# A change to a kernel

A Trainium2 kernel in raw Bass. Each change is traced through the code before it is run; then its result is given, and at the end why.

## The inputs

From the reference program:

~~~python
D_MODEL = 1024
BATCH = 1
SEQ = 256
DEPTH = 2
SSD_HEADS = 16
SSD_HEAD_DIM = 64
SSD_INNER = SSD_HEADS * SSD_HEAD_DIM
SSD_GROUPS = 2
SSD_STATE = 128
SSD_CONV = 4
SSD_CHUNK = 128
SSD_CONV_CH = SSD_INNER + 2 * SSD_GROUPS * SSD_STATE
DT_MIN = 1e-3
DT_MAX = 1e-1
SGU_WIDTH = 1024
SGU_GROUPS = 8
SGU_GROUP_DIM = SGU_WIDTH // SGU_GROUPS
SGU_CHUNK = 128
MLA_HEADS = 16
MLA_Q_RANK = 256
MLA_KV_RANK = 128
MLA_NOPE = 64
MLA_ROPE = 32
MLA_V = 64
MLA_QK = MLA_NOPE + MLA_ROPE
MLA_WIDTH = MLA_HEADS * MLA_V
ATTN_BLOCK = 128
ROPE_BASE = 10000.0
N_BRANCH = 3
IN_SSD = 2 * SSD_INNER + 2 * SSD_GROUPS * SSD_STATE + SSD_HEADS
IN_SGU = 2 * SGU_WIDTH
IN_MLA = MLA_Q_RANK + MLA_KV_RANK + MLA_ROPE
IN_GATE = N_BRANCH * D_MODEL
N_IN = IN_SSD + IN_SGU + IN_MLA + IN_GATE
FFN_DENSE = 2816
N_EXPERTS = 8
TOP_K = 2
FFN_EXPERT = 3584
N_DENSE = (DEPTH + 1) // 2
N_MOE = DEPTH // 2
EPS = 1e-6
LN_EPS = 1e-5
kernel_name = 'hybrid_ssd_sgu_mla_moe_block'
~~~

The reference program's inputs, by name, type and shape:

~~~text
x: float32 [1, 256, 1024]
mix_norm_g: float32 [2, 1024]
w_in: float32 [2, 1024, 8112]
conv_w: float32 [2, 4, 1536]
conv_b: float32 [2, 1536]
dt_bias: float32 [2, 16]
a_log: float32 [2, 16]
d_skip: float32 [2, 16]
ssd_norm_g: float32 [2, 1024]
sgu_ln_g: float32 [2, 1024]
sgu_ln_b: float32 [2, 1024]
sgu_w: float32 [2, 8, 128, 128]
sgu_b: float32 [2, 8, 128]
q_norm_g: float32 [2, 256]
w_uq: float32 [2, 256, 1536]
kv_norm_g: float32 [2, 128]
w_ukv: float32 [2, 128, 2048]
q_head_g: float32 [2, 96]
k_head_g: float32 [2, 96]
w_br_ssd: float32 [2, 1024, 1024]
w_br_sgu: float32 [2, 1024, 1024]
w_br_mla: float32 [2, 1024, 1024]
w_out: float32 [2, 1024, 1024]
ffn_norm_g: float32 [2, 1024]
ffn_w_gate: float32 [1, 1024, 2816]
ffn_w_up: float32 [1, 1024, 2816]
ffn_w_down: float32 [1, 2816, 1024]
router_w: float32 [1, 1024, 8]
moe_w_gate: float32 [1, 8, 1024, 3584]
moe_w_up: float32 [1, 8, 1024, 3584]
moe_w_down: float32 [1, 8, 3584, 1024]
~~~

## The kernel

This version passes the check below. Parts that the changes do not touch are left out, as marked.

~~~python
from contextlib import ExitStack
import concourse.bass as bass
from concourse import mybir
ALU = mybir.AluOpType
ACT = mybir.ActivationFunctionType
F32 = mybir.dt.float32
I32 = mybir.dt.int32
F32R = mybir.dt.float32r
AX = mybir.AxisListType
P = 128
NT = 2
D = 1024
KD = D // P
DEPTH = 2
HEADS = 16
HD = 64
QK = 96
NOPE = 64
# ... lines 19 to 24 left out
N = 512
# ... lines 26 to 28 left out
EXPERTS = 8
MAX_ITEMS = 11
ITEM_SLOTS = 16
# ... lines 32 to 47 left out
N_CONST = _at
# ... lines 49 to 79 left out
    for kind, i in attention_order():
# ... lines 81 to 93 left out
        for panel, first in CLAIMED_BEFORE.items():
# ... lines 95 to 100 left out
    bank, turn = {}, 0
# ... lines 102 to 142 left out
    for kind, i in attention_order():
# ... lines 144 to 168 left out
MOE_PANELS = [(c, N) for c in range(0, FFN_EXPERT, N)]
# ... lines 170 to 176 left out
AHEAD = 4
# ... lines 178 to 185 left out
        name, last = job[:-1], job[-1]
# ... lines 187 to 205 left out
    for c, (use, r) in enumerate(MIXER_PIECES):
# ... lines 207 to 217 left out
class Split:
    def __init__(self, widths):
# ... lines 220 to 225 left out
        self.at = {x: u for u, x in enumerate(self.order)}
        self.pieces = []
        self.first = []
        for u, (kind, i) in enumerate(self.order):
            self.first.append(len(self.pieces))
            step = D if kind == "down" else KD // 4 * widths[i]
            total = (widths[i] // P if kind == "down" else KD) * (D if kind == "down" else widths[i])
# ... lines 233 to 236 left out
DENSE = Split([w for _, w in DENSE_PANELS])
MOE = Split([w for _, w in MOE_PANELS])
# ... lines 239 to 242 left out
SCATTER_BANKS = (6, 7, 1, 3)
# ... lines 244 to 255 left out
DENSE_ADDS = {"panel_done": len(DENSE.order), "piece_used": len(DENSE.pieces) - len(DENSE.order),
# ... lines 257 to 260 left out
class Chain:
    def __init__(self, eng, sem):
        self.eng, self.sem, self.n = eng, sem, 0
    def mark(self, ins):
        self.n += 1
        ins.then_inc(self.sem, 1)
    def sync(self):
        self.eng.wait_ge(self.sem, self.n)
    def link(self, ins):
        self.mark(ins)
        self.sync()
def hybrid_trunk(nc, A, out):
    with ExitStack() as ctx:
        def sb(name, shape, dt=F32):
            return ctx.enter_context(nc.sbuf_tensor(name, shape, dt))
        x = sb("x", [P, NT, D])
        rows_of = sb("rows_of", [P, EXPERTS, 2], I32)
        hT = sb("hT", [P, KD, NT * P])
        hT_base = nc.sbuf_base - 4 * KD * NT * P
        slot_words = sb("slot_words", [P, 48])
        const = sb("const", [P, N_CONST])
        vec = sb("vec", [P, P])
        cols = sb("cols", [P, N_ROWS])
        heads_b = sb("heads_b", [P, 3, HEADS])
        gain_b = sb("gain_b", [P, 2, QK])
# ... lines 286 to 293 stand in the diff
        sb("arena", [P, free])
        arena_base = nc.sbuf_base - 4 * free
        ps = ctx.enter_context(nc.psum_tensor("ps", [P, 8, N], F32))
# ... lines 297 to 299 left out
        def piece(at, *shape):
            n = 1
            for s in shape:
                n *= s
            assert at + n <= free, (at, n, free)
            n_pieces[0] += 1
            v = nc.alloc_sbuf_tensor_at(f"piece{n_pieces[0]}", [P] + list(shape), F32, offset=arena_base + 4 * at)[:]
            return v, at + -(-n // 8) * 8
        slots = [piece(s * SLOT, SLOT)[0] for s in range(MOE_RING)]
        at = RING * SLOT
# ... lines 310 to 312 left out
        kT, _ = piece(at, HEADS, NT * P)
        xin, at = piece(at, 2, 2, NT * P + TAPS - 1)
        xc, at = piece(at, CONV_CHUNKS, NT * P)
        qT, _ = piece(at, HEADS, NT * P)
        xh, at = piece(at, NT, D)
        tmp, _ = piece(at_conv + KD * NT * P, HEADS * QK)
        key_sq, _ = piece(at_conv + KD * NT * P, NT * HEADS * NOPE)
        xs, at = piece(at, NT, D)
        o, _ = piece(at, NT, D)
        q, at = piece(at, NT, HEADS * QK)
        at += 48
        at_k = at
        k, at = piece(at, NT, HEADS * QK)
        v, at = piece(at, NT, HEADS, HD)
        prob, _ = piece(at, 2, N)
        probT, _ = piece(at + 2 * N, 2, N)
        lat, _ = piece(at, NT, LAT_DT)
        sgu_wT, _ = piece(at, 8, P)
        mt, at = piece(at, 4, N)
        xn, _ = piece(at, NT, D)
        u, at = piece(at, NT, D)
        vs, at = piece(at, NT, D)
        sgu_raw, _ = piece(at, 8, P)
        cbm, _ = piece(at + 8 * P, 4, P)
        at_yT = at
        yT, at = piece(at, KD, NT * P)
        latT, _ = piece(at, 3, NT * P)
        b_tok, _ = piece(at + 3 * NT * P, 2, P)
        gate, at = piece(at, NT, N)
        prev, _ = piece(at, 2, N)
        xd, _ = piece(at + 2 * N, D)
        merged, at = piece(at, NT, D)
        at_mixer_hi = at
        assert at + MIXER_HI_SLOTS * D <= free
        at = MOE_RING * SLOT
        fn, at = piece(at, NT, D)
        at_sg = at
        sg, at = piece(at, NT, N)
        at_h = at
        h, at = piece(at, NT, N)
        at_xg = at
        xg, at = piece(at, KD, P)
        at_y = at
        rows_, at = piece(at, D)
        pick, at = piece(at, NT, P)
        wpick, at = piece(at, NT, P)
        at_place = at
        at += NT * P
        items, at = piece(at, 8, ITEM_SLOTS * EXPERTS)
        pos_item, at = piece(at, NT, ITEM_SLOTS)
        route, at = piece(at, 12, NT, EXPERTS)
# ... lines 364 to 376 left out
        ssd_hi = over("ssd_hi", arena_base, at_conv, [KD, NT * P])
        yT_hi = over("yT_hi", arena_base, at_k, [KD, NT * P])
        hid_hi = over("hid_hi", arena_base, at, [NT, N])
        hid_lo = over("hid_lo", arena_base, at + NT * N, [NT, N])
        at += 2 * NT * N
        xg_hi = over("xg_hi", arena_base, at, [KD, P])
# ... lines 383 to 389 stand in the diff
            s_at[0] += n
            assert s_at[0] <= 512
            return small[:, s_at[0] - n:s_at[0]]
        def by(ap, **kw):
            (n1, s1), = [(a, b) for a, b in kw.items()]
            return ap.rearrange(f"p (a {n1}) -> p a {n1}", **{n1: s1})
# ... lines 396 to 400 left out
        adt = by(tiny(32), h=HEADS)
# ... lines 402 to 413 left out
        nmx = by(tiny(8), h=4)
        rsum = by(tiny(32), h=HEADS)
        rinv = by(tiny(32), h=HEADS)
        bn = tiny(24).rearrange("p (a b c) -> p a b c", a=NT, b=2)
        mv = by(tiny(4), h=2)
        lrs = tiny(2)
# ... lines 420 to 428 stand in the diff
        def cst(name, n):
            return const[:, CONST[name]:CONST[name] + n]
        ident = cst("ident", P)
        tri = cst("tri", P)
        before = cst("before", P)
        slot_no = cst("slot", P)
# ... lines 435 to 437 left out
        def col(name, i, n=1):
            return cols[:, ROWS[name] + i:ROWS[name] + i + n]
        def spread(ap, n):
            return ap.unsqueeze(2).to_broadcast([ap.shape[0], ap.shape[1], n])
        def repeat(ap, n):
            return ap.unsqueeze(1).to_broadcast([ap.shape[0], n, ap.shape[1]])
        def sem(name):
            return ctx.enter_context(nc.semaphore(name))
        const_in = sem("const_in")
        setup_done = sem("setup_done")
# ... lines 448 to 470 left out
        dve_steps = local("dve_steps")
        small_in = local("small_in")
        dt_in = local("dt_in")
        S = {name: local(name) for name in (
# ... lines 475 to 479 left out
            "prob_made", "o_made", "var_made", "vroot_made", "v_normed", "fsquared", "fmean_made",
            "frooted", "frs_made", "fn_made", "sg_made", "h_made", "t_full", "hid_hi_made", "hid_made",
# ... lines 482 to 488 stand in the diff
        bank_uses = [sum(bank_of(name) == b for name in JOBS) for b in range(8)]
        splitters = {}
# ... lines 491 to 520 left out
        def take(eng, name):
            keep_ahead(eng, name)
            job_done(eng, name)
            return ps[:, bank_of(name)]
        def give(name, ins):
            ins.then_inc(bank_free[bank_of(name)], 1)
# ... lines 527 to 533 left out
        def split_pieces(eng, split, done_, upto, slot_of, one_piece, wait_full):
            while done_[0] < min(upto, len(split.pieces)):
                c = done_[0]
                u, at_, n, last = split.pieces[c]
# ... lines 538 to 544 left out
                wait_panel(eng, split, "down", i - (1 if tiles == 2 else 2), past, before)
# ... lines 546 to 549 left out
        def hi_free(eng, split, c, past, before):
            c += past * len(split.pieces)
            if c >= HI_SLOTS:
# ... lines 553 to 555 left out
                if last:
                    eng.wait_ge(S["panel_done"], before["panel_done"] + u + 1)
                else:
                    eng.wait_ge(S["piece_used"], before["piece_used"] + c - HI_SLOTS + 1 - u)
# ... lines 560 to 576 left out
        block = ctx.enter_context(nc.Block())
        @block.sync
# ... lines 579 to 585 stand in the diff
                    name, src, c, width = PANELS[use]
                    s, n = use % RING, use // RING
                    kc = chunks_of.get(src, KD)
                    sp.wait_ge(ring_used[s], L * LAYER_FILLS[s] + n + 1)
# ... lines 590 to 597 left out
                sp.wait_ge(vec_used, L + 1)
                for name, src, n in (("mix", "mix_norm_g", 8), ("ffn", "ffn_norm_g", 8), ("conv_b", "conv_b", 12),
                                     ("ssd", "ssd_norm_g", 8), ("q", "q_norm_g", 2), ("kv", "kv_norm_g", 1),
                                     ("ln_g", "sgu_ln_g", 8), ("ln_b", "sgu_ln_b", 8)):
                    sp.dma_start(vec[ROWS[name]:ROWS[name] + n, :],
                                 A[src][one, :].rearrange("a (r c) -> (a r) c", c=P)).then_inc(vec_in, 16)
                for name, src in (("q_head", "q_head_g"), ("k_head", "k_head_g")):
                    sp.dma_start(vec[ROWS[name]:ROWS[name] + 1, 0:QK], A[src][one, :]).then_inc(vec_in, 16)
                sp.dma_start(vec[ROWS["conv_w"]:ROWS["conv_w"] + 48, :],
                             A["conv_w"][one].rearrange("a k (r c) -> (a k r) c", c=P)).then_inc(vec_in, 16)
# ... lines 608 to 645 left out
            for e in range(EXPERTS):
                for u in range(len(MOE.order)):
                    s, n = moe_slot(u), u // MOE_RING
                    if e == 0 and n == 0 and s in SLOT_FREE_AFTER:
                        sp.wait_ge(bank_full, (DEPTH - 1) * len(JOBS) + JOB[SLOT_FREE_AFTER[s]] + 1)
                    sp.wait_ge(ring_used[s], e * ITEM_USES + uses0[s] + n + 1)
                    moe_panel(u, slice(e, e + 1))
            sp.wait_ge(routed, 1)
            n_items = sp.value_load(item_tab[0:1, ITEM_SLOTS:ITEM_SLOTS + 1], min_val=EXPERTS, max_val=MAX_ITEMS)
            with sp.Fori(STRAIGHT, n_items) as i:
                with sp.If(i < n_items - 1):
                    e2 = sp.value_load(item_tab[0:1, bass.ds(i + 1, 1)], min_val=0, max_val=EXPERTS - 1)
                    for u in range(len(MOE.order)):
                        s, n = moe_slot(u), u // MOE_RING
                        sp.wait_ge(ring_used[s], (i + 1) * ITEM_USES + (uses0[s] + n + 1))
                        moe_panel(u, bass.ds(e2, 1))
            for half in range(2):
                for t in range(NT):
                    sp.wait_ge(finished, 2 * half + t + 1)
                    cs_ = slice(half * N, (half + 1) * N)
                    sp.dma_start(out[0, t * P:(t + 1) * P, cs_], x[:, t, cs_]).then_inc(stored, 16)
            sp.wait_ge(stored, 64)
        @block.gpsimd
# ... lines 669 to 675 stand in the diff
                pool.sem_inc(ring_used[s], 1)
            pool.sem_inc(vec_used, 1)
# ... lines 678 to 685 left out
            for e in range(STRAIGHT):
                if e:
                    pool.wait_ge(S["slots_made"], e)
# ... lines 689 to 691 left out
                pool.wait_ge(S["slots_made"], e + 2)
# ... lines 693 to 708 left out
        def _(pe):
# ... lines 710 to 718 left out
            def stay_awake(n, a, b):
                for _ in range(n):
                    pe.matmul(ps[:, b], a[:, 0:P], a[:, 0:N], start=True, stop=True)
# ... lines 722 to 738 left out
            def htile(kk, t):
                return hT[:, kk, t * P:(t + 1) * P]
# ... lines 741 to 743 left out
            def ffn(split, tiles, slot_of, lhs, acc, before, before_turn=None, before_down=None, past=0, in_first=None,
                    turn_late=True):
                n_panels = len(split.widths)
                panels_past, pieces_past = past * len(split.order), past * len(split.pieces)
                hidden_past = past * n_panels
                def turn_hidden(i):
                    pe.wait_ge(S["h_made"], before["h_made"] + hidden_past + i + 1)
                    for t in range(tiles):
                        for j in range(split.widths[i] // P):
                            last = pe.transpose(ps[:, 2 + t, j * P:(j + 1) * P], h[:, t, j * P:(j + 1) * P], ident)
                    last.then_inc(S["t_full"], 1)
                for c, (u, at_, n, ends) in enumerate(split.pieces):
# ... lines 756 to 766 left out
                    for t in range(tiles):
# ... lines 768 to 778 left out
                        else:
                            b = ps[:, (0 if kind == "gate" else 2) + t, 0:width]
                            for j in range(n // width):
                                kk = at_ // width + j
                                a_hi, a_lo = lhs(kk, t)
                                cs_ = slice(j * width, (j + 1) * width)
                                pe.matmul(b, a_hi, hi[:, cs_], start=(kk == 0), stop=False)
                                pe.matmul(b, a_hi, lo[:, cs_], start=False, stop=False)
                                last = pe.matmul(b, a_lo, hi[:, cs_], start=False, stop=(kk == KD - 1))
                    last.then_inc(S["panel_done" if ends else "piece_used"], 1)
                    if at_ == 0:
# ... lines 790 to 795 stand in the diff
                        unreleased.append((s, S["panel_done"], before["panel_done"] + panels_past + u + 1))
                        if kind == "up" and i == 0:
                            if before_turn:
                                before_turn()
                            if not turn_late:
# ... lines 801 to 807 stand in the diff
            pe.wait_ge(setup_done, 4)
            for L in range(DEPTH):
# ... lines 810 to 826 left out
                def project(name, lhs, upto=4, between=None):
                    s, _, width = panel(name)
                    banks = [bank(f"{name}{t}") for t in range(NT)]
                    def quarters(first, end):
                        for r in range(first, end):
                            hi, lo = split_piece()
                            for t in range(NT):
                                b = banks[t][:, 0:width]
                                for j in range(2):
                                    kk = 2 * r + j
# ... lines 837 to 906 left out
                passed(pe, "adt_made", 1)
                b = bank("cs")
# ... lines 909 to 915 stand in the diff
                    passed(pe, "lat_normed", t + 1)
                    turn_over(f"latT{t}", [lat[:, t, c * P:(c + 1) * P] for c in range(3)])
# ... lines 918 to 1070 left out
                if L < 1:
# ... lines 1072 to 1077 left out
                    ffn(DENSE, NT, dense_slot, hsplit, lambda t, half: ps[:, 4 + 2 * t + half], NOTHING,
                        in_first=second_half)
                    release()
# ... lines 1081 to 1103 stand in the diff
                    for t in range(NT):
                        last = pe.matmul(ps[:, 6 + c // 4, c % 4 * P:(c % 4 + 1) * P], fn[:, t, c * P:(c + 1) * P],
                                         pick[:, t, :], start=(t == 0), stop=(t == NT - 1))
                    if c % 4 == 3:
                        last.then_inc(S["gathered"], 1)
            def scatter(copied, placed):
                if placed:
                    pe.wait_ge(S["wpickT_made"], placed)
                for j in range(4):
                    half, t = j // 2, j % 2
                    if t == 0:
                        pe.wait_ge(S["y_copied"], copied - 1 + half)
                    pe.matmul(ps[:, SCATTER_BANKS[j]], place_T[:, t, :], y_hi[:, half * N:(half + 1) * N],
                              start=True, stop=False)
                    pe.matmul(ps[:, SCATTER_BANKS[j]], place_T[:, t, :], y_lo[half][:],
                              start=False, stop=True).then_inc(S["scattered"], 1)
# ... lines 1120 to 1124 left out
            def find_rows(e):
                pe.wait_ge(S["table_made"], 1)
                pe.wait_ge(S["picked"], e + 1)
                if e:
                    pe.wait_ge(S["slots_made"], e)
                for t in range(NT):
                    last = pe.matmul(ps[:, 3, 0:3], pick[:, t, :], found_by[:, e, t, :], start=(t == 0), stop=(t == NT - 1))
                last.then_inc(S["indexed"], 1)
            def turn_rows(e):
                pe.wait_ge(rows_in, 16 * e)
                for c in range(KD):
                    last = pe.transpose(ps[:, 6 + c // 4, c % 4 * P:(c % 4 + 1) * P], rows_[:, c * P:(c + 1) * P], ident)
                    if c % 4 == 3:
                        last.then_inc(S["gathered"], 1)
            def straight_block(e):
# ... lines 1140 to 1148 stand in the diff
                        pe.wait_ge(S["y_hi_made"], 2 * e)
                def before_down():
# ... lines 1151 to 1153 left out
                ffn(MOE, 1, moe_slot, lambda kk, t: (xg_hi[:, kk, :], xg_lo[:, kk, :]), lambda t, half: ps[:, 4 + half],
                    DENSE_ADDS, before_turn, before_down, e, in_panels)
            def expert_block(past, before, copied, placed, added, picks, weights, in_first=None):
# ... lines 1157 to 1159 left out
                def before_down():
                    if added:
                        pe.wait_ge(S["added"], added)
                    gather(picks)
                    turn_weights(weights)
                ffn(MOE, 1, moe_slot, lambda kk, t: (xg_hi[:, kk, :], xg_lo[:, kk, :]), lambda t, half: ps[:, 4 + half],
# ... lines 1166 to 1171 stand in the diff
            release()
            pe.sem_inc(arrived, 1)
# ... lines 1174 to 1179 stand in the diff
                pe.sem_inc(arrived, 1)
            begin(pe, n_items)
            scatter(2, 0)
        @block.scalar
        def _(act):
            def copy_out(name, out_ap, in_ap):
                give(name, act.activation(out_ap, in_ap, ACT.Copy))
            def lead(hi, s, at_, n):
                act.activation(hi, slots[s][:, at_:at_ + n], ACT.Copy).then_inc(S["hi_made"], 1)
            def ffn(split, tiles, slot_of, wait_full, before, at_end=None, early=0, past=0, scale=None):
# ... lines 1190 to 1197 left out
                for i, width in enumerate(split.widths):
                    ahead(split.through("gate", i) + AHEAD)
                    wait_panel(act, split, "gate", i, past, before)
                    if hidden_past + i:
                        act.wait_ge(S["h_made"], before["h_made"] + hidden_past + i)
                    if scale is None:
                        ins = act.activation(sg[:, 0:tiles, 0:width], ps[:, 0:tiles, 0:width], ACT.Silu)
                    else:
                        for t in range(tiles):
                            ins = act.activation(sg[:, t, 0:width], ps[:, t, 0:width], ACT.Silu, scale=scale[:, t:t + 1])
# ... lines 1208 to 1218 left out
            for L in range(DEPTH):
# ... lines 1220 to 1342 left out
                for t in range(NT):
                    for g in range(2):
                        cut = xh[:, t, g * N:(g + 1) * N]
                        ins = act.activation(cut, cut, ACT.Copy, scale=rsg[:, t, g:g + 1])
# ... lines 1347 to 1412 left out
                if L < 1:
# ... lines 1414 to 1420 left out
                    def lead_first(c):
                        u, at_, n, _ = DENSE.pieces[c]
# ... lines 1423 to 1438 left out
            def lead_early(past, before):
                for c in range(EARLY):
                    panel, at_, n, _ = MOE.pieces[c]
                    hi_free(act, MOE, c, past, before)
                    lead(w_hi[:, c, 0:n], moe_slot(panel), at_, n)
            first = moe_slot(0)
            def lead_first(c):
                u, at_, n, _ = MOE.pieces[c]
                lead(w_hi[:, c, 0:n], moe_slot(u), at_, n)
            act.wait_ge(ring_full[first], 16 * (uses0[first] + 1))
            job_done(act, "mT11")
            lead_first(0)
            lead_first(1)
            job_done(act, "out01")
# ... lines 1453 to 1458 stand in the diff
            for t in range(NT):
                act.activation(fn[:, t, :], x[:, t, :], ACT.Copy, scale=frs[:, t:t + 1]).then_inc(S["fn_made"], 1)
# ... lines 1461 to 1463 left out
            def place(turned, scattered):
                act.wait_ge(S["wpickT_full"], turned)
                if scattered:
                    act.wait_ge(S["scattered"], scattered)
                act.activation(place_T[:], by(ps[:, 3, 0:NT * P], h=P), ACT.Copy).then_inc(S["wpickT_made"], 1)
# ... lines 1469 to 1519 left out
        def _(dve):
            chain = Chain(dve, dve_steps)
            mark, link, sync = chain.mark, chain.link, chain.sync
# ... lines 1523 to 1525 left out
            def rest_early(past, before):
                for c in range(EARLY):
                    u, at_, n, _ = MOE.pieces[c]
                    dve.wait_ge(S["hi_made"], before["hi_made"] + past * len(MOE.pieces) + c + 1)
                    rest(w_hi[:, c, 0:n], moe_slot(u), at_, n)
            def ffn(split, tiles, slot_of, before, after=None, tokens=None, early=0, past=0, scale=None, first_ahead=AHEAD):
# ... lines 1532 to 1537 left out
                for i, width in enumerate(split.widths):
                    ahead(split.through("up", i) + (AHEAD if i else first_ahead))
                    dve.wait_ge(S["sg_made"], before["sg_made"] + hidden_past + i + 1)
                    wait_panel(dve, split, "up", i, past, before)
                    if hidden_past + i:
                        dve.wait_ge(S["t_full"], before["t_full"] + hidden_past + i)
                    if scale is None:
                        ins = dve.tensor_tensor(h[:, 0:tiles, 0:width], ps[:, 2:2 + tiles, 0:width], sg[:, 0:tiles, 0:width],
                                                ALU.mult)
                    else:
                        for t in range(tiles):
                            ins = dve.scalar_tensor_tensor(h[:, t, 0:width], ps[:, 2 + t, 0:width], scale[:, t:t + 1],
                                                           sg[:, t, 0:width], ALU.mult, ALU.mult)
                    ins.then_inc(S["h_made"], 1)
# ... lines 1552 to 1555 left out
                    dve.wait_ge(S["hid_hi_made"], before["hid_hi_made"] + hidden_past + i + 1)
                    dve.tensor_tensor(hid_lo[:, hidden_in(i, tiles), 0:width], ps[:, 2:2 + tiles, 0:width],
                                      hid_hi[:, hidden_in(i, tiles), 0:width].bitcast(F32), ALU.subtract).then_inc(S["hid_made"], 1)
                    if i == len(split.widths) - 1:
                        ahead(len(split.pieces))
                    if after:
# ... lines 1562 to 1569 stand in the diff
                def rest_mixer(upto):
                    while rests[0] < min(upto, len(MIXER_PIECES)):
                        c = rests[0]
# ... lines 1573 to 1575 left out
                        dve.tensor_tensor(lo, value, hi.bitcast(F32), ALU.subtract).then_inc(S["mixer_lo_made"], 1)
# ... lines 1577 to 1602 left out
                for i in range(6):
                    given(dve, f"xbc{i}")
                    for tap in range(TAPS):
                        for j in range(2):
# ... lines 1607 to 1611 left out
                            else:
                                ins = dve.scalar_tensor_tensor(xc[:, c, :], src, w, xc[:, c, :], ALU.mult, ALU.add)
# ... lines 1614 to 1817 left out
                def turn_keys():
# ... lines 1819 to 1825 left out
                    for t in range(NT):
                        ins = dve.tensor_tensor(by(k[:, t, :], h=QK)[:, :, NOPE:], repeat(key_pe[:, 1, t, :], HEADS),
# ... lines 1828 to 1836 left out
                for t in range(NT):
                    for n in range(2):
                        given(dve, f"u{n}{t}")
                    for hh in range(2):
                        b = take(dve, f"mx{t}{hh}")
                        for i in range(4):
                            g = 4 * hh + i
                            cut = u[:, t, g * P:(g + 1) * P]
                            ins = dve.scalar_tensor_tensor(cut, b[:, i * P:(i + 1) * P], col("sgu_b", g), cut,
# ... lines 1846 to 1896 left out
                def turned_x(hh):
                    for t in range(NT):
                        b = take(dve, f"ft{t}{hh}")
                        give(f"ft{t}{hh}", dve.tensor_tensor(hT[:, 4 * hh:4 * hh + 4, t * P:(t + 1) * P], by(b, h=P),
                                                             spread(col("ffn", 4 * hh, 4), P), ALU.mult))
# ... lines 1902 to 1907 left out
                def rest_first(c):
                    u, at_, n, _ = DENSE.pieces[c]
                    dve.wait_ge(S["hi_made"], c + 1)
                    rest(w_hi[:, c, 0:n], dense_slot(u), at_, n)
                if L < 1:
# ... lines 1913 to 1929 left out
                    for t in range(NT):
                        if t:
                            dve.wait_ge(S["panel_done"], len(DENSE.order))
                        for half in range(2):
                            cut = x[:, t, half * N:(half + 1) * N]
                            dve.tensor_tensor(cut, ps[:, 4 + 2 * t + half], cut, ALU.add).then_inc(x_made, 1)
            def rest_first(c):
# ... lines 1937 to 1948 stand in the diff
            dve.reciprocal(frs, frs).then_inc(S["frs_made"], 1)
# ... lines 1950 to 1973 stand in the diff
            def weights_of(e):
                return [r(9)[:, t, e:e + 1] for t in range(NT)]
            def more_places_of(item):
                return [pos_item[:, t, bass.ds(item, 1)] for t in range(NT)]
            def weights_before(item):
                return [w_item[:, t, bass.ds(item, 1)] for t in range(NT)]
            def pick_tokens(pos):
                for t in range(NT):
                    ins = dve.tensor_scalar(pick[:, t, :], slot_no, pos[t], None, ALU.is_equal)
                ins.then_inc(S["picked"], 1)
            def place_tokens(pos):
                for t in range(NT):
                    ins = dve.tensor_scalar(wpick[:, t, :], slot_no, pos[t], None, ALU.is_equal)
                ins.then_inc(S["w_picked"], 1)
# ... lines 1988 to 1990 left out
                    dve.tensor_tensor(xg[:, 4 * hh:4 * hh + 4, :], by(ps[:, 6 + hh], h=P), spread(col("ffn", 4 * hh, 4), P),
                                      ALU.mult).then_inc(S["xg_made"], 1)
            def rest_of_tokens(hi_made):
                dve.wait_ge(S["xg_hi_made"], hi_made)
                dve.tensor_tensor(xg_lo[:], xg, xg_hi[:].bitcast(F32), ALU.subtract).then_inc(S["xg_lo_made"], 1)
            def rest_of_y(hi_made):
                for half in range(2):
                    dve.wait_ge(S["y_hi_made"], hi_made + half + 1)
                    dve.tensor_tensor(y_lo[half][:], ps[:, 4 + half], y_hi[:, half * N:(half + 1) * N].bitcast(F32),
                                      ALU.subtract).then_inc(S["y_copied"], 1)
            def add_outputs(signal, scattered, weight, halves_signal=(1,)):
                for j in range(4):
                    half, t = j // 2, j % 2
                    dve.wait_ge(S["scattered"], scattered + j + 1)
                    cut = x[:, t, half * N:(half + 1) * N]
                    ins = dve.scalar_tensor_tensor(cut, ps[:, SCATTER_BANKS[j]], weight[t], cut, ALU.mult, ALU.add)
                    if half in halves_signal:
                        ins.then_inc(signal, 1)
            big, rank = items[:, 5, 0:E8], items[:, 5, E8:2 * E8]
# ... lines 2010 to 2015 stand in the diff
                    link(dve.tensor_tensor(rank[:, e:E8], rank[:, e:E8], big[:, e - 1:e].to_broadcast([P, E8 - e]), ALU.add))
                number = by(cst("item", ITEM_SLOTS * E8), h=E8)
                link(dve.tensor_tensor(grid[0], number, repeat(rank, ITEM_SLOTS), ALU.is_equal))
                link(dve.tensor_tensor(grid[0], grid[0], repeat(big, ITEM_SLOTS), ALU.mult))
            def second_block_tokens(t):
                link(dve.tensor_tensor(grid[2], grid[0], repeat(r(0)[:, t, :], ITEM_SLOTS), ALU.mult))
                link(dve.tensor_reduce(pos_item[:, t, :], grid[2], AX.X, ALU.add))
# ... lines 2023 to 2026 left out
                link(dve.tensor_copy(w_item[:, t, STRAIGHT:E8 + 1], r(9)[:, t, STRAIGHT - 1:E8]))
            def list_second_blocks():
                which = by(cst("expert", ITEM_SLOTS * E8), h=E8)
                link(dve.tensor_tensor(grid[1], grid[0], which, ALU.mult))
                link(dve.tensor_reduce(expert_of, grid[1], AX.X, ALU.add))
                link(dve.tensor_reduce(items[:, 6, 0:1], big, AX.X, ALU.add))
# ... lines 2033 to 2050 stand in the diff
                spare = own_token[:, NT:NT + 1]
                dve.wait_ge(S["indexed"], e + 1)
                link(dve.tensor_copy(found[:, e, :], ps[:, 3, 0:3]))
                mark(dve.tensor_copy(goes_to[:, e, 0:1], found[:, e, 0:1]))
                link(dve.scalar_tensor_tensor(goes_to[:, e, 1:2], found[:, e, 2:3], spare, found[:, e, 0:1],
# ... lines 2056 to 2062 stand in the diff
                dve.tensor_tensor(xg_lo[:, 4 * hh:4 * hh + 4, :], xg[:, 4 * hh:4 * hh + 4, :],
                                  xg_hi[:, 4 * hh:4 * hh + 4, :].bitcast(F32), ALU.subtract).then_inc(S["xg_lo_made"], 1)
            rest_first(2)
            rest_first(3)
            link(dve.tensor_tensor(r(3)[:, :, 0:1], m2, m1, ALU.subtract))
            dve.tensor_tensor(r(3)[:, :, 0:1], r(3)[:, :, 0:1], frs.unsqueeze(2), ALU.mult).then_inc(S["gap_made"], 1)
# ... lines 2069 to 2073 left out
            mark(dve.tensor_tensor(r(8), r(8), wide(w1), ALU.mult))
            mark(dve.tensor_tensor(r(10), r(10), wide(w2), ALU.mult))
            sync()
# ... lines 2077 to 2093 stand in the diff
                    if i == 2 and e == 3:
                        list_second_blocks()
                    if i == len(MOE_PANELS) - 1:
                        rest_of_tokens(e + 3)
                ffn(MOE, 1, moe_slot, DENSE_ADDS, after, lambda: take_tokens(2 * e + 2), EARLY, e,
                    first_ahead=AHEAD if e else 1)
                rest_early(e + 1, DENSE_ADDS)
            dve.wait_ge(S["xg_lo_made"], EXPERTS + 1)
            dve.wait_ge(S["lo_made"], DENSE_ADDS["lo_made"] + STRAIGHT * len(MOE.pieces) + EARLY)
            dve.wait_ge(S["panel_done"], DENSE_ADDS["panel_done"] + STRAIGHT * len(MOE.order))
# ... lines 2104 to 2164 left out
~~~

## The check

Each version is built for the chip and then run in the instruction-level simulator with its race detector on. The run must end, and the outputs must be finite and agree with the reference within bounds. A version can fail by a data race, a semaphore race, a deadlock, NaN or inf, wrong values, a read of memory that it has not written, or a refusal by the build. The simulator fills memory that was never written with NaN and refuses most reads of bytes that still belong to an earlier tile. The race detector takes semaphore waits and drains, with what follows from them, as order. Queue order serves between TensorE's matmuls and transposes, except in the row-tile case below; on another engine it does not order a compute instruction's write after an earlier compute instruction's read, whatever the distance. It also counts as data races, when nothing orders them, two engines on one PSUM bank and 32-partition quadrant, reads included; two matmuls from different row tiles of one tiling mode into one bank and quadrant; and two Pool instructions in which different Q7 cores both read or both write the same 16 partitions, the cores being counted from each operand's start partition. A wait on an engine's compute instruction covers its earlier compute instructions. Most reads of SBUF or PSUM bytes last written under another tensor's name are refused, padding included.

## Change 1, to the kernel above

~~~diff
--- before.py
+++ after.py
@@ -286,8 +286,9 @@
         turning = sb("turning", [P, 4, NT, HALF_ROPE])
         key_pe = sb("key_pe", [P, 6, NT, 2 * HALF_ROPE])
         small = sb("small", [P, 512])
-        r_w = sb("r_w", [P, KD, EXPERTS])
-        ones = sb("ones", [P, P])
+        r_w_ones = sb("r_w_ones", [P, KD * EXPERTS + P])
+        r_w = r_w_ones[:, 0:KD * EXPERTS].rearrange("p (k e) -> p k e", e=EXPERTS)
+        ones = r_w_ones[:, KD * EXPERTS:]
         chosen = sb("chosen", [P, NT, EXPERTS])[:]
         item_tab = sb("item_tab", [1, ITEM_SLOTS + 1], I32)
         free = (nc.sbuf_bytes_remaining() if callable(nc.sbuf_bytes_remaining) else nc.sbuf_bytes_remaining) // 4 - 64
@@ -383,7 +384,8 @@
         at += KD * P
         w_hi = over("w_hi", arena_base, at, [HI_SLOTS, D])
         at += HI_SLOTS * D
-        found_by, at = piece(at, EXPERTS, NT, 3)
+        found, at = piece(at, EXPERTS, 3)
+        goes_to, at = piece(at, EXPERTS, 2)
         assert at <= free
         s_at = [0]
         def tiny(n):
@@ -420,9 +422,8 @@
         fss = tiny(2)
         frs = tiny(2)
         lss = tiny(2)
-        found = slot_words[:, 0:3 * EXPERTS].rearrange("p (e c) -> p e c", c=3)
-        goes_to = slot_words[:, 3 * EXPERTS:5 * EXPERTS].rearrange("p (e c) -> p e c", c=2)
-        own_token = slot_words[:, 5 * EXPERTS:5 * EXPERTS + NT + 1]
+        found_by = slot_words[:].rearrange("p (e t c) -> p e t c", e=EXPERTS, t=NT)
+        own_token = tiny(NT + 1)
         q_scale = by(ssh[:, 0:NT * HEADS], h=HEADS)
         k_scale = ssh[:, NT * HEADS:]
         squares = (tmp, vs.rearrange("p a b -> p (a b)")[:, 0:HEADS * QK])
@@ -482,7 +483,7 @@
             "mixer_hi_made", "mixer_lo_made", "mixer_piece_used", "h_hi_made", "h_lo_made",
             "yT_hi_made", "yT_lo_made", "hi_made", "lo_made", "piece_used", "panel_done", "hT_hi_made", "hT_lo_made",
             "first_tile_made", "mean_inverted", "second_normed", "picked", "w_picked", "y_hi_made", "gathered", "xg_made", "xg_hi_made", "xg_lo_made", "wpickT_full", "wpickT_made",
-            "y_copied", "scattered", "added", "dt_exp", "table_made", "indexed", "slots_made",
+            "y_copied", "scattered", "added", "dt_exp", "table_made", "indexed", "slots_made", "totals",
             "logits", "chosen", "ranks", "gap_made", "gap_exp")}
         assert numbers == list(range(numbers[0], numbers[0] + len(numbers)))
         cleared = range(numbers[0], numbers[-1] + 1)
@@ -579,7 +580,7 @@
         def _(sp):
             sp.dma_start(x[:], A["x"][0].rearrange("(t p) d -> p t d", p=P)).then_inc(const_in, 16)
             sp.dma_start(const[:], A["const"]).then_inc(const_in, 16)
-            sp.dma_start(r_w[:], A["router_w"][0].rearrange("(k p) e -> p k e", p=P)).then_inc(const_in, 16)
+            sp.dma_start(r_w, A["router_w"][0].rearrange("(k p) e -> p k e", p=P)).then_inc(const_in, 16)
             for L in range(DEPTH):
                 one = slice(L, L + 1)
                 def panel(use):
@@ -669,7 +670,7 @@
         def _(pool):
             pool.memset(vec[:], 0.0).then_inc(setup_done, 1)
             pool.memset(xin[:, :, :, 0:TAPS - 1], 0.0).then_inc(setup_done, 1)
-            pool.memset(ones[:], 1.0).then_inc(setup_done, 1)
+            pool.memset(ones, 1.0).then_inc(setup_done, 1)
             pool.memset(small[:], 0.0).then_inc(setup_done, 1)
             pool.wait_ge(setup_done, 4)
             for s in range(MOE_RING):
@@ -790,6 +791,8 @@
                         release()
                     if turn_late and kind == "gate" and i == 1 and at_ == 0:
                         turn_hidden(0)
+                    if before_down and kind == "down" and i == n_panels - 2 and at_ == 0:
+                        turn_hidden(n_panels - 1)
                     if in_first:
                         in_first(c)
                     if ends:
@@ -801,7 +804,6 @@
                                 turn_hidden(0)
                         if kind == "up" and i == n_panels - 1 and before_down:
                             before_down()
-                            turn_hidden(i)
                         if kind == "down" and i + 1 < n_panels - (1 if before_down else 0):
                             turn_hidden(i + 1)
             pe.wait_ge(const_in, 48)
@@ -909,7 +911,7 @@
                 for c in range(NT):
                     pe.matmul(b[:, c * HEADS:(c + 1) * HEADS], tri, adt[:, c, :], start=True, stop=True)
                 for c in range(NT):
-                    last = pe.matmul(b[:, (2 + c) * HEADS:(3 + c) * HEADS], ones[:], adt[:, c, :],
+                    last = pe.matmul(b[:, (2 + c) * HEADS:(3 + c) * HEADS], ones, adt[:, c, :],
                                      start=True, stop=True)
                 done(last)
                 for t in range(NT):
@@ -1081,23 +1083,24 @@
             for hh in range(2):
                 if hh:
                     turn_x(hh)
+                    pe.wait_ge(S["lo_made"], DENSE_ADDS["lo_made"] + 1)
+                    stay_awake(3, w_hi[:, 0, :], 5)
                 for t in range(NT):
                     given(pe, f"ft{t}{hh}")
-                for t in range(NT):
                     for kk in range(4 * hh, 4 * hh + 4):
-                        last = pe.matmul(ps[:, 3 * t, 0:EXPERTS], htile(kk, t), r_w[:, kk, :],
+                        last = pe.matmul(ps[:, 3 * t, 0:P], htile(kk, t), r_w_ones[:, kk * EXPERTS:kk * EXPERTS + P],
                                          start=(kk == 0), stop=(kk == KD - 1))
             last.then_inc(S["logits"], 1)
             pe.wait_ge(S["lo_made"], DENSE_ADDS["lo_made"] + 2)
-            stay_awake(6, w_hi[:, 0, :], 5)
+            stay_awake(8, w_hi[:, 0, :], 5)
             pe.wait_ge(S["chosen"], 1)
             E8 = EXPERTS
             pe.matmul(ps[:, 1, 0:E8], before, chosen[:, 0, :], start=True, stop=True)
             pe.matmul(ps[:, 1, E8:2 * E8], before, chosen[:, 1, :], start=True, stop=False)
-            pe.matmul(ps[:, 1, E8:2 * E8], ones[:], chosen[:, 0, :], start=False, stop=True)
-            pe.matmul(ps[:, 1, 2 * E8:3 * E8], ones[:], chosen[:, 0, :], start=True, stop=False)
-            pe.matmul(ps[:, 1, 2 * E8:3 * E8], ones[:], chosen[:, 1, :], start=False, stop=True
-                      ).then_inc(S["ranks"], 1)
+            pe.matmul(ps[:, 1, E8:2 * E8], ones, chosen[:, 0, :], start=False, stop=True).then_inc(S["ranks"], 1)
+            pe.matmul(ps[:, 1, 2 * E8:3 * E8], ones, chosen[:, 0, :], start=True, stop=False)
+            pe.matmul(ps[:, 1, 2 * E8:3 * E8], ones, chosen[:, 1, :], start=False, stop=True).then_inc(S["totals"], 1)
+            stay_awake(3, w_hi[:, 0, :], 5)
             def gather(picks):
                 pe.wait_ge(S["picked"], picks)
                 for c in range(KD):
@@ -1140,9 +1143,9 @@
                 def in_panels(c):
                     if e == 0 and c == 1:
                         pe.wait_ge(S["xg_lo_made"], 2)
-                    if e == 0 and c == MOE.first[MOE.at[("gate", 2)]]:
+                    if e == 0 and c == MOE.first[MOE.at[("gate", 3)]]:
                         find_rows(0)
-                    if c == MOE.first[MOE.at[("gate", 4)]]:
+                    if c == MOE.first[MOE.at[("gate", 5)]]:
                         find_rows(e + 1)
                 def before_turn():
                     if e:
@@ -1166,6 +1169,7 @@
                     before, before_turn, before_down, past, in_first, turn_late=not copied)
             pe.wait_ge(S["fn_made"], 2)
             gather(1)
+            stay_awake(5, w_hi[:, 0, :], 5)
             for e in range(STRAIGHT):
                 pe.wait_ge(S["xg_lo_made"], e + 2 if e else 1)
                 straight_block(e)
@@ -1174,6 +1178,8 @@
             pe.wait_ge(routed, 1)
             n_items = pe.value_load(item_tab[0:1, ITEM_SLOTS:ITEM_SLOTS + 1], min_val=EXPERTS, max_val=MAX_ITEMS)
             with pe.Fori(STRAIGHT, n_items) as item:
+                for _ in range(4):
+                    pe.matmul(ps[:, 0, 0:2 * P], ident, const[:, 0:2 * P], start=True, stop=True)
                 begin(pe, item)
                 expert_block(0, CLEARED, 2, 0, 2, 1, 1)
                 release()
@@ -1453,6 +1459,8 @@
             lead_first(2)
             lead_first(3)
             square_sums()
+            b = take(act, "ft11")
+            copy_out("ft11", hT[:, KD // 2:, P:], by(b, h=P))
             passed(act, "fmean_made", 1)
             act.activation(frs, fss, ACT.Sqrt).then_inc(S["frooted"], 1)
             passed(act, "frs_made", 1)
@@ -1562,8 +1570,20 @@
                         after(i)
             def root_mean(sums, n, eps, signal):
                 dve.tensor_scalar(sums, sums, 1.0 / n, eps, ALU.mult, ALU.add).then_inc(signal, 1)
+            def number_tokens():
+                link(dve.tensor_reduce(own_token[:, 0:1], before, AX.X, ALU.add))
+                link(dve.tensor_scalar(own_token[:, 0:1], own_token[:, 0:1], -1.0, float(P - 1), ALU.mult, ALU.add))
+                for t in range(1, NT + 1):
+                    mark(dve.tensor_scalar(own_token[:, t:t + 1], own_token[:, 0:1], float(t * P), None, ALU.add))
+                sync()
+                for t in range(NT):
+                    mark(dve.tensor_scalar(found_by[:, :, t, 0:1], cst("expert", EXPERTS).unsqueeze(2), 0.0,
+                                           own_token[:, t:t + 1], ALU.mult, ALU.add))
+                    mark(dve.tensor_scalar(found_by[:, :, t, 2:3], cst("expert", EXPERTS).unsqueeze(2), 0.0, 1.0,
+                                           ALU.mult, ALU.add))
             dve.wait_ge(const_in, 48)
             dve.wait_ge(setup_done, 4)
+            number_tokens()
             for L in range(DEPTH):
                 layer[id(dve)] = L
                 rests = [0]
@@ -1937,12 +1957,17 @@
                 u, at_, n, _ = MOE.pieces[c]
                 dve.wait_ge(S["hi_made"], DENSE_ADDS["hi_made"] + c + 1)
                 rest(w_hi[:, c, 0:n], moe_slot(u), at_, n)
+            def copied_x(pairs):
+                for t, hh in pairs:
+                    b = take(dve, f"ft{t}{hh}")
+                    give(f"ft{t}{hh}", dve.tensor_copy(hT[:, 4 * hh:4 * hh + 4, t * P:(t + 1) * P], by(b, h=P)))
             rest_first(0)
             add_out(0)
-            turned_x(0)
+            dve.tensor_tensor(r_w, r_w, spread(col("ffn", 0, KD), EXPERTS), ALU.mult)
+            copied_x(((0, 0), (1, 0)))
             rest_first(1)
             add_out(1)
-            turned_x(1)
+            copied_x(((0, 1),))
             passed(dve, "fsquared", 2)
             root_mean(fss, D, EPS, S["fmean_made"])
             passed(dve, "frooted", 1)
@@ -1950,24 +1975,36 @@
             def r(n):
                 return route[:, n]
             expert2 = by(cst("expert", NT * EXPERTS), h=EXPERTS)
+            number, which = (cst(name, EXPERTS * EXPERTS).unsqueeze(1).to_broadcast([P, NT, EXPERTS * EXPERTS])
+                             for name in ("item", "expert"))
+            link(dve.tensor_tensor(by(items[:, 2, :], h=EXPERTS * EXPERTS), which, number, ALU.is_lt))
             dve.wait_ge(S["logits"], 1)
             link(dve.tensor_copy(r(0), ps[:, 0:4:3, 0:EXPERTS]))
-            m1, m2, low = (r(n)[:, :, 0:1] for n in (1, 2, 5))
+            m1, m2 = (r(n)[:, :, 0:1] for n in (1, 2))
             def wide(a):
                 return a.to_broadcast([P, NT, EXPERTS])
-            def choose(logits, top, out_):
-                link(dve.tensor_reduce(top, logits, AX.X, ALU.max))
-                link(dve.tensor_tensor(r(6), logits, wide(top), ALU.is_equal))
-                link(dve.scalar_tensor_tensor(r(7), expert2, float(EXPERTS), r(6), ALU.subtract, ALU.mult))
-                link(dve.tensor_reduce(low, r(7), AX.X, ALU.min))
-                link(dve.tensor_tensor(out_, r(7), wide(low), ALU.is_equal))
-            choose(r(0), m1, r(8))
-            link(dve.scalar_tensor_tensor(r(9), r(8), -1e30, r(0), ALU.mult, ALU.add))
-            choose(r(9), m2, r(10))
-            dve.tensor_tensor(chosen, r(8), r(10), ALU.add).then_inc(S["chosen"], 1)
+            def pairs(n):
+                return items[:, n, :].rearrange("p (t e f) -> p t e f", t=NT, e=EXPERTS)
+            shape = [P, NT, EXPERTS, EXPERTS]
+            rivals, own = (r(0).unsqueeze(n).to_broadcast(shape) for n in (2, 3))
+            mark(dve.tensor_tensor(pairs(0), rivals, own, ALU.is_gt))
+            link(dve.tensor_tensor(pairs(1), rivals, own, ALU.is_equal))
+            link(dve.tensor_tensor(pairs(1), pairs(1), pairs(2), ALU.mult))
+            link(dve.tensor_tensor(pairs(0), pairs(0), pairs(1), ALU.add))
+            link(dve.tensor_reduce(r(6), pairs(0), AX.X, ALU.add))
+            dve.tensor_scalar(chosen, r(6), 2.0, None, ALU.is_lt).then_inc(S["chosen"], 1)
+            E8 = EXPERTS
             dve.wait_ge(S["ranks"], 1)
-            E8 = EXPERTS
-            link(dve.scalar_tensor_tensor(r(0), by(ps[:, 1, 0:NT * E8], h=E8), 1.0, chosen, ALU.add, ALU.mult))
+            link(dve.tensor_copy(r(7), by(ps[:, 1, 0:NT * E8], h=E8)))
+            for t in range(NT):
+                ins = dve.tensor_scalar(pick[:, t, :], slot_no, r(7)[:, t, 0:1], chosen[:, t, 0:1], ALU.is_equal, ALU.mult)
+            ins.then_inc(S["picked"], 1)
+            mark(dve.tensor_reduce(m1, r(0), AX.X, ALU.max))
+            mark(dve.tensor_scalar(r(8), r(6), 0.0, None, ALU.is_equal))
+            link(dve.tensor_scalar(r(10), r(6), 1.0, None, ALU.is_equal))
+            link(dve.tensor_tensor(r(9), r(10), r(0), ALU.mult))
+            link(dve.tensor_reduce(m2, r(9), AX.X, ALU.add))
+            link(dve.scalar_tensor_tensor(r(0), r(7), 1.0, chosen, ALU.add, ALU.mult))
             link(dve.tensor_scalar(r(0), r(0), -1.0, None, ALU.add))
             def places_of(e):
                 return [r(0)[:, t, e:e + 1] for t in range(NT)]
@@ -2010,6 +2047,7 @@
             grid = [by(items[:, n, :], h=E8) for n in range(4)]
             expert_of = items[:, 4, 0:ITEM_SLOTS]
             def rank_second_blocks():
+                dve.wait_ge(S["totals"], 1)
                 link(dve.tensor_scalar(big, ps[:, 1, 2 * E8:3 * E8], float(P), None, ALU.is_gt))
                 link(dve.tensor_scalar(rank, cst("expert", E8), 0.0, float(E8), ALU.mult, ALU.add))
                 for e in range(1, E8):
@@ -2033,18 +2071,9 @@
                 link(dve.tensor_scalar(items[:, 6, 0:1], items[:, 6, 0:1], float(EXPERTS), None, ALU.add))
                 link(dve.tensor_copy(item_tab[0:1, 0:ITEM_SLOTS], expert_of[0:1, :]))
                 dve.tensor_copy(item_tab[0:1, ITEM_SLOTS:ITEM_SLOTS + 1], items[0:1, 6, 0:1]).then_inc(routed, 1)
-            def number_tokens():
-                link(dve.tensor_reduce(own_token[:, 0:1], before, AX.X, ALU.add))
-                link(dve.tensor_scalar(own_token[:, 0:1], own_token[:, 0:1], -1.0, float(P - 1), ALU.mult, ALU.add))
-                for t in range(1, NT + 1):
-                    mark(dve.tensor_scalar(own_token[:, t:t + 1], own_token[:, 0:1], float(t * P), None, ALU.add))
-                sync()
-                for t in range(NT):
-                    mark(dve.tensor_scalar(found_by[:, :, t, 0:1], cst("expert", EXPERTS).unsqueeze(2), 0.0,
-                                           own_token[:, t:t + 1], ALU.mult, ALU.add))
+            def weigh_tokens():
+                for t in range(NT):
                     mark(dve.tensor_copy(found_by[:, :, t, 1:2], r(9)[:, t, :].unsqueeze(2)))
-                    mark(dve.tensor_scalar(found_by[:, :, t, 2:3], cst("expert", EXPERTS).unsqueeze(2), 0.0, 1.0,
-                                           ALU.mult, ALU.add))
                 sync()
                 dve.tensor_copy(small[:, 509:510], small[:, 510:511]).then_inc(S["table_made"], 1)
             def take_rows(e):
@@ -2056,7 +2085,6 @@
                                               ALU.mult, ALU.subtract))
                 link(dve.tensor_scalar(goes_to[:, e, 1:2], goes_to[:, e, 1:2], -1.0, spare, ALU.mult, ALU.add))
                 dve.tensor_copy(rows_of[:, e, :], goes_to[:, e, :]).then_inc(S["slots_made"], 1)
-            pick_tokens(places_of(0))
             take_tokens(0)
             for hh in range(2):
                 dve.wait_ge(S["xg_hi_made"], hh + 1)
@@ -2077,17 +2105,17 @@
             link(dve.tensor_tensor(r(9), r(8), r(10), ALU.add))
             for e in range(STRAIGHT):
                 def after(i):
-                    if i == 0 and e == 0:
-                        number_tokens()
-                    if i == 2:
+                    if i == 1 and e == 0:
+                        weigh_tokens()
+                    if i == 3:
                         if e == 0:
                             take_rows(0)
                         pick_tokens(places_of(e + 1))
-                    if i == 4:
+                    if i == 5:
                         take_rows(e + 1)
                         if e == STRAIGHT - 1:
                             place_tokens(places_of(e))
-                    if i == 2 and e == 0:
+                    if i == 5 and e == 0:
                         rank_second_blocks()
                     if i == 2 and e in (1, 2):
                         second_block_tokens(e - 1)
~~~

### Trace

1. The hunks, in order.
- `r_w` and `ones` become views of one tensor `r_w_ones`, [128, 64+128].
- `found` and `goes_to` move to arena pieces; `found_by` leaves the arena.
- `found_by` becomes a view of `slot_words`; `own_token` comes from `tiny(3)`.
- New semaphore `totals`.
- The `r_w` DMA and the `ones` memset use the views.
- PE `ffn`: `turn_hidden(n_panels - 1)` moves behind the first piece of down panel n_panels-2.
- Router: the matmuls write 128 columns of banks 0 and 3 inside the `given` loop; more `stay_awake` into bank 5; `ranks` and `totals` are split.
- `find_rows` moves from gate 2/4 to gate 3/5 (bank 3).
- Four filler matmuls into bank 0 at the head of the PE `Fori`.
- ACT takes job `ft11` and copies it to `hT`.
- DVE: `number_tokens` moves to the start; `copied_x` replaces `turned_x`; a new `tensor_tensor` scales `r_w` in place.
- DVE: top-2 by pairwise ranks in `items`; the first `pick` is written directly.
- `rank_second_blocks` waits on `totals`; `weigh_tokens` is split off; the `after(i)` hooks move.

2. Shapes and space. `found_by` is 8·2·3 = 48 words, which is `slot_words` [P, 48]. The arena loses 48 words and gains 24 + 16 = 40. `tiny` grows by 3 words; the running total sits in omitted lines. For kk = 7 the moving slice is columns 56:184 of 192, inside the tensor. `pairs(n)` is 2·8·8 = 128 = `ITEM_SLOTS * EXPERTS`. All of these fit.

3. First writers. `r_w_ones` columns 0:64 come from the DMA (`const_in`, 16 × 3 = 48) and 64:192 from the memset (`setup_done`). The ranges are disjoint and under one name. PE waits `const_in` 48 and `setup_done` 4, so the wide slice reads written bytes. The extra PSUM columns 8:128 hold unused sums, and DVE copies only `0:EXPERTS`.

4. The new scaling. `dve.tensor_tensor(r_w, r_w, spread(col("ffn", 0, KD), EXPERTS), ALU.mult)` carries no `then_inc`, `mark` or `link`. Does PE read it in order? The next DVE instructions are `copied_x(((0, 0), (1, 0)))`, whose copies `give` by incrementing `bank_free`. PE runs `given(pe, "ft00")` before its first router matmul. By its name and by its use on DVE (`given(dve, f"xbc{i}")`) it waits for that give; its body is left out. A wait on an engine's compute instruction covers its earlier compute instructions, so the wait on the `ft00` copy covers the scaling. Read and write inside the one instruction overlap exactly. The code stands after the layer loop, so it runs once. Closed by `given(pe, f"ft{t}{hh}")`.

5. Router arithmetic. Before: hT = xᵀ·g, times r_w. Now: hT = xᵀ, times g·r_w, with g indexed by (p, k) on both sides. The logits agree up to rounding. Groups for t = 0 and 1 sit in banks 0 and 3, so neither `start` clears the other's bits. `stay_awake(3, ..., 5)` uses bank 5 with its own `start=True`, in the middle of neither bank. Bank 5 was already written at this place; the new call is earlier, between the hh = 0 and hh = 1 matmuls. If `ft01` or `ft11` mapped to bank 5, the filler would overwrite it after `turn_x(1)`. `bank_of` is left out. The same holds for banks 0 and 3 being written at t = 0 before `given(pe, "ft10")`.

6. Job `ft11` on ACT. `take(act, "ft11")` waits for PE's transposes, and `copy_out` gives the bank. PE reaches `given(pe, "ft11")` after `lo_made` +1, which `rest_first(0)` supplies early. ACT's `square_sums()` precedes the take and needs only DVE's `add_out(1)`. DVE's `passed(dve, "fsquared", 2)` does not depend on the copy. No cycle forms. `hT[:, 4:, 128:]` is [128, 4, 128], matching `by(b, h=P)`. Whether `ft01` and `ft11` share a bank lies in omitted lines; a shared bank would be handed on through `bank_free`.

7. `number_tokens` at the start. It reads `before` and `expert` after `const_in` 48 and writes `own_token` in `small` after `setup_done` 4. The final marks have no `sync`, but later links of the same chain, and the `sync()` in `weigh_tokens` before `table_made`, cover them.

8. Top-2 by rank. `items[:, 2]` = (which < number) over 64 entries: with `item` the row index e and `expert` the column index f, this is f < e. `rivals` is logit[f], `own` is logit[e]. Rank = count of greater + count of equal with lower index. The `mark` on `pairs(0)` is covered by the following link. Rank < 2 gives `chosen`; rank 0 gives `r(8)`, rank 1 `r(10)`; `m2` is the sum of `r(10)·r(0)`. This equals the old selection, ties included. `m1` reads `r(0)` under a mark, covered by the link on `r(10)` before `r(0)` is overwritten. `chosen` is read again on DVE only after `ranks`, which follows PE's wait on `chosen`.

9. First pick. (slot == r7)·chosen equals the old compare against (r7+1)·chosen − 1, since −1 matches no slot. Both pointer scalars are fp32 in SBUF. `picked` still reaches 1 once.

10. Bank 1, the `ranks` split. PE issues five matmuls into `ps[:, 1]`. `ranks` now fires on the third (columns 8:16). The fourth and fifth write columns 16:24 with no wait before them, and the fifth increments `totals`. DVE runs `dve.wait_ge(S["ranks"], 1)` and then `link(dve.tensor_copy(r(7), by(ps[:, 1, 0:NT * E8], h=E8)))`, reading columns 0:16 on all 128 partitions. Is that read ordered against matmuls four and five? DVE waits on `totals` only inside `rank_second_blocks`, far later. PE's next waits (`fn_made`, `picked`) come after matmul five. So no semaphore orders the two, in either direction. The columns differ, but the Trainium skill, "PSUM — Partial Sum Buffer", states that two engines on one bank and quadrant collide even at disjoint columns, and the check counts this as a data race. In the passing code `ranks` sat on the fifth matmul, which closed it. The pair is unordered on every schedule.

11. Later places. `find_rows` at gate 3 and 5 pairs with `after(1)`, `after(3)`, `after(5)`: `weigh_tokens` at i = 1 precedes gate 3; `take_rows(0)` and `pick_tokens` at i = 3 precede gate 5; `take_rows(e + 1)` at i = 5 follows it. The panel order is omitted. The moved `turn_hidden` and the bank 0 fillers depend on omitted waits too. All come after step 10 in the run.

12. Weighing. No printed line points to a build refusal. Steps 4, 7, 8 and 9 close; step 5 leaves a possible earlier bank conflict of the same kind in unseen lines. Step 10 is certain from printed lines: PE writes bank 1 while DVE reads it. The forecast is a data race on PSUM bank 1.

Verdict before the run: it fails with a data race (chance of passing: 5 in 100).

### Result

The version failed with a data race.

~~~text
PsumBankConflict: PSUM bank conflict (core 0): DVE READ(ps) and the earlier PE WRITE(ps) both use PSUM bank 1, partitions 0-31, and nothing orders them: the earlier instruction is PE instruction #4442 and engine DVE is only synchronized with PE instructions through #4440.
Prior Instruction I-6326 :  PE Matmult out=[dt.float32@ps_set+528:[[4096, 128], [1, 8]]] in=[dt.float32@chosen_set+8:[[16, 128], [1, 8]], dt.float32@r_w_ones_set+64:[[192, 128], [1, 128]]] start_tensor_calc=False stop_tensor_calc=True tile_size=(128, 128) tile_position=(0, 0)  update:S[totals]++1
Current Instruction I-17266 : DVE TensorCopy wait:S[ranks]>=1 out=[dt.float32@piece46_94_set+112:[[192, 128], [1, 16]]] in=[dt.float32@ps_set+512:[[4096, 128], [1, 16]]]  update:S[dve_steps]++1
~~~

## Trying a fix

Step 10 found this fault: I-6326, PE #4442, is the fifth matmul, incrementing `totals`; I-17266 is DVE's `r(7)` copy, synchronized only through #4440, the third. A repair must keep both totals matmuls behind that copy; waiting on `picked` does so and keeps the early `ranks`.

~~~diff
--- before.py
+++ after.py
@@ -1099,7 +1099,8 @@
             pe.matmul(ps[:, 1, E8:2 * E8], before, chosen[:, 1, :], start=True, stop=False)
             pe.matmul(ps[:, 1, E8:2 * E8], ones, chosen[:, 0, :], start=False, stop=True).then_inc(S["ranks"], 1)
+            stay_awake(3, w_hi[:, 0, :], 5)
+            pe.wait_ge(S["picked"], 1)
             pe.matmul(ps[:, 1, 2 * E8:3 * E8], ones, chosen[:, 0, :], start=True, stop=False)
             pe.matmul(ps[:, 1, 2 * E8:3 * E8], ones, chosen[:, 1, :], start=False, stop=True).then_inc(S["totals"], 1)
-            stay_awake(3, w_hi[:, 0, :], 5)
             def gather(picks):
                 pe.wait_ge(S["picked"], picks)
~~~

The first `picked` increment follows DVE's bank 1 copy, so the wait orders both later writes after that read, and `totals` orders the read in `rank_second_blocks` after them. No cycle forms: `picked` 1 needs only `ranks`, which is already signalled, and `gather(1)` waits for the same count. No count or space changes. The remaining risk is a second fault in the moved `find_rows`, the moved `turn_hidden` or the loop's bank 0 fillers, whose surrounding lines are partly left out. Chance of passing: 85 in 100.

The patched version passed the check.

The run confirms that the wait on `picked` cures the conflict and that no fault hidden behind it shows in the check; a chip run was not made. Early `ranks` stays; the totals matmuls give up their overlap with DVE's copy and pick writes. "A repair must keep both totals matmuls behind that copy" is too strong: `ranks` on the fifth matmul would also order the pair, at the cost of the early start.

## Why change 1 failed

The check's rule decides it: two engines on one PSUM bank and 32-partition quadrant race unless ordered, whatever the columns. Before the change, `ranks` on the last of the five matmuls covered them all.

A chip would be harmed if the accesses overlap (not run): the Trainium skill, "PSUM — Partial Sum Buffer", reports a collision error and wrong reads even at disjoint columns.

The trace in hindsight. The forecast was right, and by the real cause; step 10 decided it. One statement in step 5 is false, though the forecast does not rest on it: it has banks 0 and 3 written at t = 0 before `given(pe, "ft10")`, but the matmuls write `ps[:, 3 * t, 0:P]`, so at t = 0 only bank 0 is written, and bank 3 is first written at t = 1, after that `given`.

Step 4 rested on a guess at the left-out body of `given`. Steps 5, 6 and 11 rested on left-out lines (`bank_of`, the panel order, the waits in `ffn`). The failing run reached the bank 1 read without an earlier report, and the patched version passed with the moved hooks, the moved `turn_hidden` and the bank 0 fillers in place. That settles these doubts for the check, though no run tested any of those hunks alone.

To carry over. When one PE completion increment is split so that a reader starts earlier, list the matmuls issued after the new increment and check that none writes the bank and quadrant being read unless a wait orders it. Disjoint columns do not separate them. A different bank or a different 32-partition quadrant does, and so does a wait: the reader's on the last write, or the later writes' on the read.
